# A change to a kernel

A Trainium2 kernel in raw Bass. Each change is traced through the code before it is run; then its result is given, and at the end why.

## The inputs

From the reference program:

~~~python
D_MODEL = 1024
BATCH = 1
SEQ = 1024
DEPTH = 1
DEC_BATCH = 8
DEC_SEQ = 4
PAST_LEN = 8192
PAGE_SIZE = 128
N_BRANCH = 4
BRANCH_W = D_MODEL // 2
CONV_A_W = 3
A_GROUPS = 8
RET_HEADS = 4
RET_DK = BRANCH_W // RET_HEADS
RET_DV = BRANCH_W // RET_HEADS
ROPE_BASE = 10000.0
CONV_C_W = 31
C_GROUPS = 8
ML_HEADS = 4
ML_DK = BRANCH_W // ML_HEADS
CHUNK = 128
EPS = 1e-6
N_IN = 16 * BRANCH_W + 2 * ML_HEADS + N_BRANCH * D_MODEL
kernel_name = "hybrid_gated_parallel_conv_retnet_conformer_mlstm_step"
_drawn_inputs = setup_inputs
def setup_inputs(seed: int = 0) -> dict:
    key = jax.random.key(seed)
    ks = jax.random.split(key, 24)
    W = BRANCH_W
    f32 = jnp.float32
    def nrm(k, shape, s):
        return jax.random.normal(k, shape, f32) * s
    return {
        "x_prompt": nrm(ks[0], (BATCH, SEQ, D_MODEL), 1.0),
        "x_sample": nrm(ks[1], (DEC_BATCH, DEC_SEQ, D_MODEL), 1.0),
        "state_conv_a": nrm(ks[2], (DEPTH, DEC_BATCH, CONV_A_W - 1, W), 1.0),
        "state_ret": nrm(ks[3], (DEPTH, DEC_BATCH, RET_HEADS, RET_DK, RET_DV), 0.1),
        "state_conv_c": nrm(ks[4], (DEPTH, DEC_BATCH, CONV_C_W - 1, W), 1.0),
        "state_mlstm_C": nrm(ks[5], (DEPTH, DEC_BATCH, ML_HEADS, ML_DK, ML_DK), 0.1),
        "state_mlstm_n": nrm(ks[6], (DEPTH, DEC_BATCH, ML_HEADS, ML_DK), 0.1),
        "state_mlstm_m": nrm(ks[7], (DEPTH, DEC_BATCH, ML_HEADS), 1.0),
        "norm_g": 1.0 + nrm(ks[8], (DEPTH, D_MODEL), 0.05),
        "w_in": nrm(ks[9], (DEPTH, D_MODEL, N_IN), D_MODEL ** -0.5),
        "conv_a_w": nrm(ks[10], (DEPTH, CONV_A_W, W), CONV_A_W ** -0.5),
        "conv_c_w": nrm(ks[11], (DEPTH, CONV_C_W, W), CONV_C_W ** -0.5),
        "conv_c_b": nrm(ks[12], (DEPTH, W), 0.02),
        "ln_c_g": 1.0 + nrm(ks[13], (DEPTH, W), 0.05),
        "ln_c_b": nrm(ks[14], (DEPTH, W), 0.02),
        "ret_gn_g": 1.0 + nrm(ks[15], (DEPTH, W), 0.05),
        "ml_gn_g": 1.0 + nrm(ks[16], (DEPTH, W), 0.05),
        "ml_gate_b": jnp.concatenate([nrm(ks[17], (DEPTH, ML_HEADS), 0.1),
                                      jnp.linspace(3.0, 6.0, ML_HEADS, dtype=f32)[None, :]
                                      + nrm(ks[18], (DEPTH, ML_HEADS), 0.1)], axis=-1),
        "w_br": nrm(ks[19], (DEPTH, N_BRANCH, W, D_MODEL), W ** -0.5),
        "w_out": nrm(ks[20], (DEPTH, D_MODEL, D_MODEL), D_MODEL ** -0.5),
        "final_g": 1.0 + nrm(ks[21], (D_MODEL,), 0.05),
    }
def setup_inputs(seed=0):
    import zlib
    import numpy as np
    out = dict(_drawn_inputs(seed))
    spreads = {}
    factors = {'conv_c_b': 8.0, 'ln_c_g': 5.531, 'ln_c_b': 32.543, 'ret_gn_g': 4.073, 'ml_gn_g': 3.991}
    for name, (base, spread) in spreads.items():
        noise = np.random.default_rng([zlib.crc32(name.encode()), seed]).standard_normal(out[name].shape)
        drawn = base * np.exp(spread * noise) if base else spread * noise
        out[name] = __import__('jax').numpy.asarray(drawn.astype(out[name].dtype))
    for name, factor in factors.items():
        out[name] = (out[name] * factor).astype(out[name].dtype)
    return out
~~~

## The kernel

This version passes the check below. Parts that the changes do not touch are left out, as marked.

~~~python
from contextlib import ExitStack
import concourse.bass as bass
from concourse import mybir
F32 = mybir.dt.float32
F32R = mybir.dt.float32r
ALU = mybir.AluOpType
ACT = mybir.ActivationFunctionType
P = 128
D = 1024
KD = D // P
TP, NB, TS = 1024, 8, 4
NS = NB * TS
T = TP + NS
BLK = T // 3
W = 512
HEADS = 4
CH = TP // P
EPS = 1e-6
KSCALE = float(P) ** -0.5
# ... lines 20 to 23 left out
BANKS = 6
KP = 3
V_CW, V_AW, V_CB, V_LG, V_LB, V_RG, V_MG = 0, 31, 34, 35, 36, 37, 38
NV = 39
C_ID = 0
# ... lines 29 to 32 left out
def make_plan():
# ... lines 34 to 39 left out
    def phase(group, tasks):
        first, at = len(units), 0
        for g in group:
            unit(*g)
        blocks = [(u, b) for u in range(first, len(units)) for b in range(3)]
        if not first:
            blocks[:6] = [(u, b) for b in range(3) for u in range(2)]
        for u, b in blocks:
            for half in range(2):
                plan.append(("blk", u, b, half))
                if b == 2 and half:
                    plan.append(("next",))
                plan.extend(tasks.pop(at, ()))
                at += 1
        for more in sorted(tasks):
            plan.extend(tasks[more])
    def spread(steps, start, stride):
        out = {}
        for i, s in enumerate(steps):
            out.setdefault(int(start + i * stride), []).extend(s)
        return out
    def attention(hd):
        t = [[("a", hd, 0)]]
        t += [[("b", hd, c - 1), ("a", hd, c)] for c in range(1, CH)]
        t += [[("b", hd, CH - 1), ("as", hd)], [("bs1", hd), ("pn", hd)], [("bs2", hd)],
              [("pr", hd)], [], [("pt", hd, 0)], [("pt", hd, 1)]]
        return t
    def cols(base, h):
        return ("wa", (base + h * P) // P)
    def mlstm(h):
        return [("mq", cols(5632, h), h), ("mk", cols(6144, h), h), ("mv", cols(6656, h), h), ("mo", cols(7168, h), h)]
    def ret(h):
        return [("rq", cols(2048, h), h + 4), ("rk", cols(2560, h), h + 4), ("rv", cols(3072, h), h + 4)]
    def z(hd):
        return [("z", cols(7680, hd) if hd < 4 else cols(3584, hd - 4), hd)]
    def glu(g):
        return [("cv", cols(4096, g), g), ("cg", cols(4608, g), g)]
    def branch_a(g):
        return [("ac", cols(512, g), g), ("au", cols(1024, g), g), ("ab", cols(0, g), g), ("az", cols(1536, g), g)]
    def project(n, order):
        group = []
# ... lines 81 to 96 stand in the diff
    phase(late(ret(0), z(3)) + p[:1], spread(attention(3), 0, 1.9))
    phase(p[1:], {})
    for h in range(1, 4):
        steps = attention(h + 3)
        tasks = spread(steps[:6], 0, 2)
        tasks.update(spread(steps[6:], 12, 1.3))
        phase(late(ret(h), z(h + 3)), tasks)
    p = project(1, 1)
    phase(late(glu(0), z(7)) + p[:1], spread(attention(7), 0, 1.5))
# ... lines 106 to 124 left out
    extra = []
# ... lines 126 to 146 left out
    for o in order:
        if isinstance(o, int):
            where[o] = len(full)
            full.append(splits[o])
        else:
            full.append((("wo", o[1]), ("keep", o[1])))
    for r in range(RING):
        full.append((("wo", 6 + r), ("last", r)))
    full.append((("wo", 5), ("keep", 5)))
    units = [(k, i, where[s]) for k, i, s in units]
    return units, full, plan
# ... lines 158 to 165 stand in the diff
    n, out = {"A": 0, "V": 0}, []
    for kind, _, _ in UNITS:
        for _ in range(3):
            e = FREES[kind]
            n[e] += 1
            out.append((e, n[e]))
    return out
FREED = freed_counts()
def running(kinds):
    n, out = 0, {}
    for u, (kind, _, _) in enumerate(UNITS):
# ... lines 177 to 187 left out
def hybrid_step(nc, xT, xtok, ngain, wa, wg, wi, wb, wo, vec, fg, gbias, c1, c2, decay, rot, ah, chist, m0, st,
                y, sa_p, sa_s, sc_p, sc_s, o_p, o_s, om_p, om_s):
    ctx = ExitStack()
    with ctx:
        base = -(-nc.sbuf_base // 32) * 32
        spot = [base]
        def at(name, shape, dt, offset):
            return nc.alloc_sbuf_tensor_at(name, shape, dt, offset=offset)
# ... lines 196 to 202 left out
        def sem(name):
            return ctx.enter_context(nc.semaphore(name))
        h_hi = sb("h_hi", [P, KD, T], F32R)
        h_lo = sb("h_lo", [P, KD, T], F32R)
        acc_at = spot[0]
# ... lines 208 to 210 left out
        o_lo = sb("o_lo", [P, HEADS, T], F32R)
        w_hi = [sb(f"w_hi{i}", [P, D], F32R) for i in range(RING)]
        w_lo = [sb(f"w_lo{i}", [P, D], F32R) for i in range(RING)]
        stage = [sb(f"stage{i}", [P, D]) for i in range(RING)]
        cst = sb("cst", [P, C1])
        vc = sb("vc", [P, HEADS, NV])
        eps = sb("eps", [P, 1])
        ng = sb("ng", [P, KD])
# ... lines 219 to 226 stand in the diff
        buf_at = [x_at, x_at + 12 * T]
        zs_at = spot[0]
        zs = sb("zs", [P, T])
        tab_at = spot[0]
        tab = sb("tab", [P, T])
# ... lines 232 to 237 stand in the diff
        rb = at("rb", [P, BLK], F32, sg_at)
        v1s = at("v1s", [P, P + 1], F32, o_at + 12 * T)
        kx = at("kx", [P, NB, P], F32, o_at + 28 * T)
# ... lines 241 to 249 left out
        mv = sb("mv", [P, CH + 1, 2])
# ... lines 251 to 260 left out
        cst2 = sb("cst2", [P, C2])
        assert spot[0] <= o_at
        gif = at("gif", [8, T], F32, zs_at)
# ... lines 264 to 285 left out
        gb = sb("gb", [8, 1])
# ... lines 287 to 314 left out
        bank = [ctx.enter_context(nc.psum_tensor(f"bank{i}", [P, 512], F32)) for i in range(BANKS)]
        tb = ctx.enter_context(nc.psum_tensor("tb", [P, 512], F32))
        pb = ctx.enter_context(nc.psum_tensor("pb", [P, 512], F32))
        ident = cst[:, C_ID:C_ID + P]
        nm_row = nc.dram_tensor("nm_row", [CH * HEADS, P], F32, kind="Internal").ap()
        xt_in = [sem(f"xt_in{i}") for i in range(6)]
        const_in = sem("const_in")
        w_in = [sem(f"w_in{i}") for i in range(RING)]
        hi_done = sem("hi_done")
        lo_done = sem("lo_done")
# ... lines 325 to 338 stand in the diff
        hl_pool = sem("hl_pool")
        act_step = sem("act_step")
        dve_step = sem("dve_step")
# ... lines 342 to 358 left out
        qkv_dve = sem("qkv_dve")
# ... lines 360 to 369 left out
        smp_in = sem("smp_in")
# ... lines 371 to 386 left out
        late_in = sem("late_in")
# ... lines 388 to 400 left out
        def tok(b):
            return slice(b * BLK, (b + 1) * BLK)
# ... lines 403 to 426 left out
        def walk(handlers):
            for step in PLAN:
                if step[0] in handlers:
                    handlers[step[0]](*step[1:])
# ... lines 431 to 445 left out
            def wait(self):
                self.eng.wait_ge(self.s, self.n)
        @block.sync
        def _(sp):
# ... lines 450 to 474 stand in the diff
            for i in range(9):
                r0 = i * P if i < 8 else T - P
                if i >= 2:
                    sp.wait_ge(y_sum, 2 * (i - 1))
                sp.dma_start(xr[i % 2][:, :], xtok[r0:r0 + P, :]).then_inc(xr_in[i % 2], 16)
        @block.tensor
        def _(pe):
# ... lines 482 to 517 stand in the diff
                    pe.wait_ge(olo_done, 4 * info[0] + 4)
                if n >= BANKS:
                    e, c = FREED[n - BANKS]
                    pe.wait_ge(freed[e], c)
                blk_half(u, b, 0)
            def blk_half(u, b, half):
                kind = UNITS[u][0]
                n, nk = place(u, b), (4 if kind == "p" else KD)
                a_hi, a_lo = (o_hi, o_lo) if kind == "p" else (h_hi, h_lo)
                for k in range(nk // 2 * half, nk // 2 * (half + 1)):
# ... lines 528 to 532 left out
                    mm = pe.matmul(out, lo, a_hi[:, k, tok(b)], start=False, stop=(k == nk - 1))
                if half:
                    mm.then_inc(blk_done, 1)
            def m1():
                pe.wait_ge(gate_act, 1)
                for c in range(CH + 1):
                    r = P if c < CH else NS
                    mm = pe.transpose(tb[0:r, 8 * c:8 * c + 8], gif[0:8, seg(c)], ident[0:8, 0:8])
                mm.then_inc(gate_pe, 1)
            def m3():
# ... lines 543 to 546 left out
            def m4():
# ... lines 548 to 551 left out
                pe.transpose(pb[0:4, 288:320], ff[0:NS, 32:36], ident[0:NS, 0:NS]).then_inc(gate_pe, 1)
            def m5():
                pe.wait_ge(gate_dve, 5)
                pe.matmul(tb[0:1, 0:32], cm[1][:, P - 1:P], ident[0:32, 0:32], start=True, stop=True)
                pe.matmul(tb[0:1, 32:64], ft[:, P - 1:P], ident[0:32, 0:32], start=True, stop=True).then_inc(gate_pe, 1)
            def m6():
# ... lines 558 to 561 left out
                for h in range(HEADS):
                    mm = pe.matmul(tb[:, 192 + 8 * h:200 + 8 * h], ident[0:4, h:h + 1].to_broadcast([4, P]), dms[:, :],
                                   start=True, stop=True)
                mm.then_inc(gate_pe, 1)
            def m7():
                pe.wait_ge(gate_dve, 7)
                pe.transpose(pb[:, 0:32], nm[:, :], ident[0:32, 0:32])
                for i in range(3):
                    mm = pe.transpose(pb[0:NS, 32 + 4 * i:36 + 4 * i], rs[:, i, :], ident[0:4, 0:4])
                mm.then_inc(gate_pe, 1)
            def mws():
                pe.wait_ge(gate_dve, 8)
                for h in range(HEADS):
                    mm = pe.matmul(pb[0:NS, h * NS:(h + 1) * NS], ident[0:4, h:h + 1].to_broadcast([4, NS]), rs[:, 0, :],
# ... lines 576 to 598 left out
            def b(hd, c):
                q, _, _, _ = tiles(hd)
# ... lines 601 to 616 left out
            def bs1(hd):
# ... lines 618 to 621 left out
                pe.wait_ge(smp_in, 16 * (hd + 1))
# ... lines 623 to 627 left out
            def state_half(hd, half):
                e = width(hd)
                for i in range(4):
                    out = tb[:, 129 * i:129 * i + e] if i < 3 else pb[:, 258:258 + e]
                    mm = pe.matmul(out, kx[:, 4 * half + i, :], v1s[:, 0:e], start=True, stop=True)
                mm.then_inc(upd_ready, 1)
            def bs2(hd):
                pe.wait_ge(upd_done, 2 * hd + 1)
                state_half(hd, 1)
            def pt(hd, half):
                pe.wait_ge(norm_done, hd + 1)
                if half == 0:
                    pe.wait_ge(upd_done, 2 * hd + 2)
                    for g, t in ((0, tb), (1, pb)):
                        for c in range(4):
                            mm = pe.transpose(t[:, c * P:(c + 1) * P], rt[:, 4 * g + c, 0:P], ident)
                        mm.then_inc(pt_ready, 1)
                else:
                    pe.wait_ge(pt_used, 3 * hd + 1)
                    pe.transpose(tb[:, 0:NS], rt[0:NS, CH, 0:P], ident[0:NS, 0:NS]).then_inc(pt_ready, 1)
            def ln1(b):
                pe.wait_ge(pt_used, 24)
                pe.wait_ge(ln_dve, 4 * b + 1)
                pe.matmul(tb[:, 0:BLK], ones[:, :], lnsq[:, 0, :], start=True, stop=True).then_inc(ln_pe, 1)
# ... lines 652 to 658 stand in the diff
            for i in range(9):
                s = seg(i) if i < 8 else slice(T - P, T)
                pe.wait_ge(fin_lo, i + 3)
                if i < 3:
                    for n in range(3 * NU - BANKS, 3 * NU):
                        if n % BANKS // 2 == i:
                            pe.wait_ge(freed[FREED[n][0]], FREED[n][1])
                if i >= 4:
                    pe.wait_ge(y_sum, 2 * (i - 3))
                for q in range(4):
                    out = ring[2 * (i % 4) + q // 2][:, 256 * (q % 2):256 * (q % 2) + 256]
                    for k in range(KD):
# ... lines 671 to 680 left out
                        mm = pe.matmul(out, h_lo[:, k, s], hi, start=False, stop=(k == KD - 1))
                    if q % 2:
                        mm.then_inc(y_pe, 1)
        @block.scalar
        def _(act):
            own = Chain(act, act_step)
            nxt = [0]
            def split_hi(n):
# ... lines 689 to 691 left out
                if dst[0] == "ring" and dst[1] >= RING:
                    act.wait_ge(blk_done, place(dst[1] - RING, 2) + 1)
                if dst[0] == "last":
                    act.wait_ge(blk_done, place(NU + dst[1] - RING, 2) + 1)
# ... lines 696 to 701 left out
                    act.wait_ge(acc_final, 1)
                act.activation(dst_of(dst, size)[0], stage[n % RING][:, 0:size], ACT.Copy).then_inc(hi_done, 1)
            def next_():
# ... lines 705 to 749 stand in the diff
                    act.wait_ge(sg_used, n - 1)
                act.activation(sg[n % 2][:, :], src, ACT.Sigmoid).then_inc(sg_ready, 1)
            def blk(u, b):
# ... lines 753 to 766 stand in the diff
                    if kind in ("mo", "rv") and b == 2:
                        act.wait_ge(freed["A"], FREED[n][1])
                        act.sem_inc(qkv_act, 1)
                elif kind in ("z", "az", "cz"):
                    if kind == "z" and b == 0 and 3 <= info[0] < 7:
                        act.wait_ge(qkv_dve, info[0] + 2)
                    sigmoid_to_sg(u, b, ps)
                elif kind in ("cv", "ac"):
# ... lines 775 to 777 left out
                    act.activation(cb[:, tok(b)], ps, ACT.Copy).then_inc(freed["A"], 1)
                elif kind == "cg":
                    sigmoid_to_sg(u, b, ps)
                    act.wait_ge(sg_ready, SGN[(u, b)] + 1)
                    act.sem_inc(freed["A"], 1)
                elif kind == "g":
                    m = GN[(u, b)]
                    if m >= 3:
                        act.wait_ge(gs_used, m - 2)
                    if info[1] == 0 and info[0] >= 2:
# ... lines 788 to 794 stand in the diff
                own(act.activation(ef[:, :], lf[:, :], ACT.Exp, scale=-1.0))
                own.wait()
                act.activation(ef[:, :], ef[:, :], ACT.Ln, bias=1.0).then_inc(gate_act, 1)
            def m7():
# ... lines 799 to 801 left out
            def mw(c):
                act.wait_ge(gate_dve, 9 + c)
                act.activation(wt[:, c, :, :], wt[:, c, :, :], ACT.Exp).then_inc(gate_act, 1)
            def mws():
                act.wait_ge(gate_dve, 17)
                act.activation(wts[:, :, :], wts[:, :, :], ACT.Exp).then_inc(gate_act, 1)
            def a(hd, c):
                _, ws, _ = head(hd)
# ... lines 810 to 829 left out
            def b(hd, c):
                inter, _, _ = head(hd)
# ... lines 832 to 835 left out
                if c:
                    act.activation(t1[0:r, 0:e], pb[0:r, P + 1:P + 1 + e], ACT.Copy, scale=inter(c)[0:r]).then_inc(t1_ready, 1)
# ... lines 838 to 841 left out
            def bs1(hd):
                inter, _, _ = head(hd)
# ... lines 844 to 847 left out
            def pr(hd):
                act.wait_ge(var_done, hd + 1)
                act.activation(rstd[:, :], mv[:, :, 1], ACT.Sqrt, bias=eps[:, :]).then_inc(sd_done, 1)
            def split_out(n, src, k):
                act.wait_ge(gated, n + 1)
                act.activation(o_hi[:, k, :], src[:, :], ACT.Copy).then_inc(ohi_done, 1)
            def pt(hd, half):
                if half:
                    split_out(hd, zs, hd % 4)
            def tap0(g):
# ... lines 858 to 863 left out
                for src, dst in zip(taps_of(ext[g % 2], 0, CW), halves(cc[g])):
                    act.activation(dst, src, ACT.Identity, scale=vc[:, g, V_CW:V_CW + 1],
                                   bias=vc[:, g, V_CB:V_CB + 1]).then_inc(tap0_done, 1)
# ... lines 867 to 872 left out
            def ln2(b):
                act.wait_ge(ln_pe, 2 * b + 2)
                act.activation(lnr[:, :], pb[:, 0:BLK], ACT.Sqrt, bias=eps[:, :]).then_inc(ln_act, 1)
            def ln3(g):
                act.wait_ge(ln_dve, 12 + g)
                act.activation(sl[:, :], cc[g][:, :], ACT.Sigmoid, scale=vc[:, g, V_LG:V_LG + 1],
                               bias=vc[:, g, V_LB:V_LB + 1]).then_inc(ln_act, 1)
            def blk_and_out(u, b, half):
                if not half:
                    return
                blk(u, b)
                kind, info, _ = UNITS[u]
                if b == 2 and kind in ("az", "cz"):
                    g = info[0]
                    split_out((8 if kind == "az" else 12) + g, ta if kind == "az" else cc[g], g)
            def fin_first(part):
                act.wait_ge(blk_done, place(LASTG, 2) + 1)
                act.wait_ge(acc_done, 21 + part)
# ... lines 891 to 897 stand in the diff
                next_()
            act.wait_ge(acc_final, 1)
            def fin(i):
                s = seg(i)
                act.activation(h_hi[:, :, s], acc[:, :, s], ACT.Copy).then_inc(fin_hi, 1)
            for i in range(9):
                if i + 2 < 9:
                    fin(i + 2)
# ... lines 906 to 908 left out
                act.activation(squares[:, :], yt[i % 2][:, :], ACT.Square, accum_out=ss[:, i, 0:1]).then_inc(y_sq, 1)
                act.wait_ge(y_sq, i + 1)
                act.activation(ss[:, i, 1:2], ss[:, i, 0:1], ACT.Sqrt, scale=1.0 / D, bias=eps[:, :]).then_inc(y_act, 1)
# ... lines 912 to 917 left out
        def _(pool):
            nxt = [0]
            def split_lo(n):
# ... lines 921 to 924 left out
                pool.tensor_tensor(lo, stage[n % RING][:, 0:size], hi.bitcast(F32), ALU.subtract).then_inc(lo_done, 1)
            def next_():
                if nxt[0] < NSPL:
                    split_lo(nxt[0])
# ... lines 929 to 951 stand in the diff
                pool.wait_ge(cn_final, 2 * hd + 2)
                pool.dma_start(o_p[hd], cn[hd % 2][:, :]).then_inc(cn_out[hd % 2], 16)
                if hd < 7:
                    pool.wait_ge(smp_out, 16 * (hd + 1))
                    pool.dma_start(smp[:, :, :], st[hd + 1]).then_inc(smp_in, 16)
            def split_out(n, src, k):
                pool.wait_ge(ohi_done, n + 1)
                pool.tensor_tensor(o_lo[:, k, :], src[:, :], o_hi[:, k, :].bitcast(F32), ALU.subtract).then_inc(olo_done, 1)
            def pr(hd):
# ... lines 961 to 964 left out
            def pt(hd, half):
                if half:
                    split_out(hd, zs, hd % 4)
            def blk(u, b, half):
                if not half:
                    return
                kind, info, _ = UNITS[u]
# ... lines 972 to 999 left out
            def m7():
# ... lines 1001 to 1003 left out
            def m6():
                pool.wait_ge(gate_dve, 7)
                pool.dma_start(nm_row[:, :], nm[:, :]).then_inc(nm_out, 16)
# ... lines 1007 to 1013 stand in the diff
            for i in range(2):
                pool.wait_ge(cn_out[i], 16 * 4)
                pool.wait_ge(ext_out[i], 64)
            pool.wait_ge(misc_out, 16 * 4)
        @block.vector
# ... lines 1019 to 1061 stand in the diff
            own(dve.memset(ex[:, :, :], 0.0))
            own(dve.memset(ff[:, :], 0.0))
            own(dve.memset(aa[:, :], 0.0))
# ... lines 1065 to 1068 left out
            def rotate(ps, dst, b, n):
# ... lines 1070 to 1074 left out
                TT(rb[hw:P, :], ps[hw:P, :], c, ALU.mult).then_inc(freed["V"], 1)
                own.wait()
                own(TT(dst[0:hw, :], dst[0:hw, :], rb[0:hw, :], ALU.subtract))
                dve.wait_ge(freed["V"], FREED[n][1])
                own(TT(dst[hw:P, :], dst[hw:P, :], rb[hw:P, :], ALU.add))
                own.wait()
            def blk(u, b, half):
                if not half:
                    return
                kind, info, _ = UNITS[u]
# ... lines 1085 to 1091 stand in the diff
                    dve.wait_ge(blk_done, n + 1)
                    if kind == "mk":
                        free(dve.tensor_scalar(qkv[hd % 2][:, 1, tok(b)], ps, KSCALE, None, ALU.mult))
                    else:
                        free(dve.tensor_copy(qkv[hd % 2][:, 2, tok(b)], ps))
                        if b == 2:
                            dve.wait_ge(freed["V"], FREED[n][1])
                            dve.sem_inc(qkv_dve, 1)
                elif kind in ("rq", "rk"):
                    hd = info[0]
                    dve.wait_ge(blk_done, n + 1)
                    dve.wait_ge(tab_in, 16)
                    rotate(ps, qkv[hd % 2][:, 0 if kind == "rq" else 1, tok(b)], b, n)
                    if kind == "rk" and b == 2:
                        dve.sem_inc(qkv_dve, 1)
                elif kind == "z":
# ... lines 1108 to 1111 left out
                    TT(zs[:, tok(b)], ps, sg[m % 2][:, :], ALU.mult).then_inc(sg_used, 1)
                    dve.wait_ge(sg_used, m + 1)
                    dve.sem_inc(freed["V"], 1)
                elif kind == "cg":
                    g, m = info[0], SGN[(u, b)]
                    dve.wait_ge(sg_ready, m + 1)
                    dve.wait_ge(freed["A"], FREED[n - 3][1])
# ... lines 1119 to 1130 left out
                elif kind == "au":
                    g = info[0]
                    dve.wait_ge(blk_done, n + 1)
                    dve.wait_ge(freed["A"], FREED[n - 3][1])
# ... lines 1135 to 1144 left out
                    dve.sem_inc(freed["V"], 1)
# ... lines 1146 to 1171 left out
                    dve.sem_inc(freed["V"], 1)
# ... lines 1173 to 1184 left out
                        dve.sem_inc(freed["V"], 1)
# ... lines 1186 to 1189 left out
                        dve.sem_inc(freed["V"], 1)
# ... lines 1191 to 1194 left out
            def m1():
# ... lines 1196 to 1204 left out
            def m2():
# ... lines 1206 to 1213 left out
            def m3():
# ... lines 1215 to 1221 left out
            def m4():
# ... lines 1223 to 1254 left out
            def m5():
# ... lines 1256 to 1265 left out
            def m6():
# ... lines 1267 to 1274 left out
            def m7():
# ... lines 1276 to 1290 left out
            def mw(c):
# ... lines 1292 to 1300 left out
            def mws():
# ... lines 1302 to 1372 left out
            def bs2(hd):
# ... lines 1374 to 1397 left out
            def pr(hd):
# ... lines 1399 to 1407 left out
            def pt(hd, half):
                gain = vc[:, hd % 4, (V_MG if hd < 4 else V_RG):(V_MG if hd < 4 else V_RG) + 1]
# ... lines 1410 to 1456 left out
            def ln3(g):
# ... lines 1458 to 1461 left out
                own(TT(cc[g][:, :], cc[g][:, :], sl[:, :], ALU.mult))
# ... lines 1463 to 1465 left out
                a(hd, CH)
            def fin_first(part):
                for i in range(2):
# ... lines 1469 to 1475 stand in the diff
            dve.sem_inc(acc_final, 1)
            def fin(i):
                s = seg(i)
                dve.wait_ge(fin_hi, i + 3)
                TT(h_lo[:, :, s], acc[:, :, s], h_hi[:, :, s].bitcast(F32), ALU.subtract).then_inc(fin_lo, 1)
            dve.wait_ge(late_in, 32)
            for i in range(9):
# ... lines 1483 to 1487 left out
                for q in range(2):
                    dve.wait_ge(y_pe, 2 * i + q + 1)
                    s = slice(512 * q, 512 * q + 512)
                    TT(yt[i % 2][:, s], (bank + [tb, pb])[2 * (i % 4) + q][:, :], xr[i % 2][:, s], ALU.add).then_inc(y_sum, 1)
                dve.wait_ge(y_act, i + 1)
                dve.reciprocal(ss[:, i, 1:2], ss[:, i, 1:2]).then_inc(y_rec, 1)
# ... lines 1494 to 1496 left out
                dve.scalar_tensor_tensor(yo[i % 2][:, :], yt[i % 2][:, :], ss[:, i, 1:2], fgb[:, :], ALU.mult,
                                         ALU.mult).then_inc(y_done, 1)
def _constants(np):
# ... lines 1500 to 1515 left out
    c2 = np.zeros((P, C2), f)
# ... lines 1517 to 1588 left out
~~~

## The check

Each version is built for the chip and then run in the instruction-level simulator with its race detector on. The run must end, and the outputs must be finite and agree with the reference within bounds. A version can fail by a data race, a semaphore race, a deadlock, NaN or inf, wrong values, a read of memory that it has not written, or a refusal by the build. The simulator fills memory that was never written with NaN and refuses most reads of bytes that still belong to an earlier tile.

## Change 1, to the kernel above

~~~diff
--- before.py
+++ after.py
@@ -81,16 +81,28 @@
         for j in range(KD):
             group += [("g", ("wg", n * KD + j), order, j), ("p", ("wb", n * KD + j), order, j)]
         return group
-    gates = {10: [("m1",)], 11: [("m2",)], 14: [("m3",)], 15: [("m4",)], 19: [("m5",)], 22: [("m6",)], 24: [("m7",)]}
+    gates = {16: [("m1",)], 17: [("m2",)], 20: [("m3",)], 22: [("m4",)], 25: [("m5",)], 28: [("m6",)], 30: [("m7",)]}
     for c in range(0, CH, 2):
-        gates[28 + c // 2] = [("mw", c), ("mw", c + 1)]
-    gates[32] = [("mws",)]
-    phase([("if", ("wi", 0))] + mlstm(0)[:2] + z(0) + mlstm(0)[2:], gates)
+        gates[33 + c // 2] = [("mw", c), ("mw", c + 1)]
+    gates[37] = [("mws",)]
+    for b in range(3):
+        gates.setdefault(19 + 2 * b, []).append(("renorm", b))
+    gates[3] = [("scale", 0)]
+    gates[4] = [("recip", 1)]
+    gates[7] = [("spread", 0), ("scale", 1)]
+    gates[8] = [("recip", 2)]
+    gates[9] = [("sumsq", 1)]
+    gates[11] = [("scale", 2)]
+    gates[12] = [("spread", 1)]
+    gates[13] = [("sumsq", 2)]
+    gates[15] = [("spread", 2)]
+    raw = [(k + "0", s, 0) for k, s, _ in mlstm(0)[:3]]
+    phase([("if", ("wi", 0))] + raw + z(0) + mlstm(0)[3:], gates)
     def late(group, late_unit):
         return group[:2] + late_unit + group[2:]
     for h in range(1, 4):
         if h == 1:
-            phase(mlstm(1), spread(attention(0), 1, 1.55))
+            phase(mlstm(1), spread(attention(0), 3, 1.45))
         else:
             phase(late(mlstm(h), z(h - 1)), spread(attention(h - 1), 0, 2.05))
     p = project(3, 0)
@@ -158,8 +170,11 @@
 UNITS, SPLITS, PLAN = make_plan()
 NU, NSPL = len(UNITS), len(SPLITS)
 LASTG = max(u for u in range(NU) if UNITS[u][0] == "g")
-FREES = {k: "A" for k in ("mq", "mo", "if", "rv", "cv", "cg", "ac", "g")}
-FREES |= {k: "V" for k in ("mk", "mv", "rq", "rk", "z", "au", "ab", "az", "cz", "p")}
+FREES = {k: "A" for k in ("mq", "mo", "rv", "cv", "cg", "ac", "g")}
+FREES |= {k: "V" for k in ("if", "mq0", "mk0", "mv0", "mk", "mv", "rq", "rk", "z", "au", "ab", "az", "cz", "p")}
+RAW = 4
+ROWS = [list(range(3 * g, 3 * g + 3)) for g in range(3)]
+XQ = 5
 def place(u, b):
     return 2 * b + u if u < 2 else 3 * u + b
 def freed_counts():
@@ -219,8 +234,8 @@
         ss = sb("ss", [P, 9, 2])
         x_at = spot[0]
         xt = at("xt", [P, 3, KD, BLK], F32, o_at)
-        sq = [at(f"sq{i}", [P, KD, BLK], F32, acc_at + 4 * KD * BLK * i) for i in range(2)]
-        rstd_b = at("rstd_b", [P, T], F32, acc_at + 8 * KD * BLK)
+        xq = [at(f"xq{i}", [P, D], F32, acc_at + 4 * D * i) for i in range(XQ)]
+        rstd_b = at("rstd_b", [P, T], F32, acc_at + 4 * D * XQ)
         ones = sb("ones", [P, P])
         x_at = spot[0]
         qkv = [sb(f"qkv{i}", [P, 3, T]) for i in range(2)]
@@ -232,6 +247,7 @@
         smp = sb("smp", [P, NB, P + 1])
         rt_at = spot[0]
         rt = sb("rt", [P, CH + 1, P + 1])
+        sq_out = at("sq_out", [P, D], F32, rt_at)
         sg_at = spot[0]
         sg = [sb(f"sg{i}", [P, BLK]) for i in range(2)]
         small_at = spot[0]
@@ -325,14 +341,16 @@
         blk_done = sem("blk_done")
         freed = {"A": sem("freed_by_act"), "V": sem("freed_by_dve")}
         ones_set = sem("ones_set")
+        raw_hi = sem("raw_hi")
+        raw_lo = sem("raw_lo")
+        xq_in = [sem(f"xq_in{i}") for i in range(XQ)]
         sq_done = sem("sq_done")
-        ss_done = sem("ss_done")
         sqrt_done = sem("sqrt_done")
-        hg_act = sem("hg_act")
-        half_sum = sem("half_sum")
-        hn_pool = sem("hn_pool")
+        recip_done = sem("recip_done")
+        spread_done = sem("spread_done")
+        spread_used = sem("spread_used")
         hn_dve = sem("hn_dve")
-        recip_done = sem("recip_done")
+        gif_done = sem("gif_done")
         ng_in = sem("ng_in")
         hh_done = sem("hh_done")
         hl_dve = sem("hl_dve")
@@ -450,25 +468,36 @@
             def tile(n):
                 ap = src_of(SPLITS[n][0])
                 sp.dma_start(stage[n % RING][:, 0:ap.shape[-1]], ap).then_inc(w_in[n % RING], 16)
-            for i in range(6):
+            def feature_rows(i):
                 b, k0 = i // 2, 4 * (i % 2)
                 sp.dma_start(xt[:, b, k0:k0 + 4, :], xT[b, :, k0:k0 + 4, :]).then_inc(xt_in[i], 16)
-                if i == 1:
-                    sp.dma_start(ng[:, :], ngain).then_inc(ng_in, 16)
-                    tile(0)
-                if i == 3:
-                    tile(1)
+            def token_rows(i):
+                r = P if i < CH else NS
+                if i >= XQ:
+                    sp.wait_ge(sq_done, i - XQ + 1)
+                sp.dma_start(xq[i % XQ][0:r, :], xtok[i * P:i * P + r, :]).then_inc(xq_in[i % XQ], 16)
+            sp.dma_start(ng[:, :], ngain).then_inc(ng_in, 16)
+            tile(0)
+            feature_rows(0)
+            feature_rows(1)
+            tile(1)
+            feature_rows(2)
+            feature_rows(3)
             sp.dma_start(cst[:, :], c1).then_inc(const_in, 16)
             sp.dma_start(vc[:, :, :], vec).then_inc(const_in, 16)
             sp.dma_start(m0t[:, :], m0).then_inc(const_in, 16)
             sp.dma_start(gb[:, :], gbias).then_inc(const_in, 16)
+            for i in range(3):
+                token_rows(i)
+            feature_rows(4)
+            feature_rows(5)
+            sp.dma_start(cst2[:, :], c2).then_inc(late_in, 16)
             for n in range(2, NSPL):
                 sp.wait_ge(lo_done, n - RING + 1)
                 tile(n)
                 if n == 2:
-                    sp.wait_ge(hn_dve, 3)
-                    sp.wait_ge(hn_pool, 3)
-                    sp.dma_start(cst2[:, :], c2).then_inc(late_in, 16)
+                    for i in range(3, 9):
+                        token_rows(i)
             sp.wait_ge(blk_done, 3 * NU)
             sp.wait_ge(olo_done, 16)
             sp.dma_start(fgb[:, :], fg.partition_broadcast(P)).then_inc(late_in, 16)
@@ -482,36 +511,34 @@
             def keep_busy(n):
                 for _ in range(n):
                     pe.matmul(bank[4][:, 0:P], ones[:, :], ones[:, :], start=True, stop=True)
-            def mean(b):
-                if b == 0:
-                    for i in range(2):
-                        keep_busy((12, 5)[i])
-                        pe.wait_ge(half_sum, i + 1)
-                        mm = pe.matmul(tb[:, 0:BLK], ones[:, :], sq[0][:, 4 * i, :], start=(i == 0), stop=(i == 1))
-                    mm.then_inc(ss_done, 1)
-                    return
-                for k in range(KD):
-                    if k % 4 == 0:
-                        pe.wait_ge(sq_done, 2 * b + k // 4 + 1)
-                    mm = pe.matmul((pb if b == 1 else bank[5])[:, 0:BLK], ones[:, :],
-                                   sq[b % 2][:, k, :], start=(k == 0), stop=(k == KD - 1))
-                mm.then_inc(ss_done, 1)
+            def spread(g):
+                pe.wait_ge(recip_done, g + 1)
+                if g == 0:
+                    pe.wait_ge(const_in, 64)
+                if g == 2:
+                    pe.wait_ge(spread_used, 1)
+                for j, i in enumerate(ROWS[g]):
+                    r = P if i < CH else NS
+                    mm = pe.matmul((tb, pb, tb)[g][:, j * P:j * P + r], ss[0:r, i, 1:2].to_broadcast([r, P]), ident[0:r, 0:r],
+                                   start=True, stop=True)
+                mm.then_inc(spread_done, 1)
             pe.wait_ge(ones_set, 1)
-            mean(0)
-            keep_busy(12)
-            mean(1)
-            keep_busy(14)
+            keep_busy(15)
             def blk(u, b, half):
                 kind, info, s = UNITS[u]
                 n = place(u, b)
                 if half:
+                    if u == 0:
+                        pe.wait_ge(raw_lo, 8 * b + 8)
                     blk_half(u, b, 1)
                     if n == 0:
-                        mean(2)
+                        keep_busy(5)
                     return
                 if b == 0:
                     pe.wait_ge(lo_done, s + 1)
                 if u == 0:
+                    pe.wait_ge(raw_lo, 8 * b + 4)
+                if u == RAW:
                     pe.wait_ge(hl_dve, b + 1)
                     pe.wait_ge(hl_pool, b + 1)
                 if kind == "p" and b == 0 and info[1] == 0:
@@ -652,7 +679,7 @@
             def ln2(b):
                 pe.wait_ge(ln_dve, 4 * b + 3)
                 pe.matmul(pb[:, 0:BLK], ones[:, :], lnsq[:, 0, :], start=True, stop=True).then_inc(ln_pe, 1)
-            walk({"blk": blk, "m1": m1, "m3": m3, "m4": m4, "m5": m5, "m6": m6, "m7": m7, "mws": mws,
+            walk({"blk": blk, "spread": spread, "m1": m1, "m3": m3, "m4": m4, "m5": m5, "m6": m6, "m7": m7, "mws": mws,
                   "a": a, "b": b, "as": as_, "bs1": bs1, "bs2": bs2, "pt": pt, "ln1": ln1, "ln2": ln2})
             ring = bank + [tb, pb]
             pe.wait_ge(lo_done, NSPL - 3)
@@ -705,45 +732,37 @@
                 if nxt[0] < NSPL:
                     split_hi(nxt[0])
                     nxt[0] += 1
-            def square(i):
+            def raw(i):
                 b, k0 = i // 2, 4 * (i % 2)
                 act.wait_ge(xt_in[i], 16)
-                if b == 2:
-                    act.wait_ge(ss_done, 1)
-                act.activation(sq[b % 2][:, k0:k0 + 4, :], xt[:, b, k0:k0 + 4, :], ACT.Square).then_inc(sq_done, 1)
-            def root(b):
-                act.wait_ge(ss_done, b + 1)
-                act.activation(rstd_b[:, tok(b)], (tb, pb, bank[5])[b][:, 0:BLK], ACT.Sqrt, scale=0.5,
+                for k in range(k0, k0 + 4):
+                    act.activation(h_hi[:, k, tok(b)], xt[:, b, k, :], ACT.Copy, scale=ng[:, k:k + 1]).then_inc(raw_hi, 1)
+            def sumsq(g):
+                for i in ROWS[g]:
+                    r = P if i < CH else NS
+                    act.wait_ge(xq_in[i % XQ], 16 * (i // XQ + 1))
+                    act.activation(sq_out[0:r, :], xq[i % XQ][0:r, :], ACT.Square, accum_out=ss[0:r, i, 0:1]).then_inc(sq_done, 1)
+                act.wait_ge(sq_done, 3 * g + 3)
+                act.activation(ss[:, 3 * g:3 * g + 3, 1], ss[:, 3 * g:3 * g + 3, 0], ACT.Sqrt, scale=1.0 / D,
                                bias=eps[:, :]).then_inc(sqrt_done, 1)
-            def upper(b):
-                for ready, ks in ((hn_pool, slice(0, KP)), (hn_dve, slice(KP, KD))):
-                    act.wait_ge(ready, b + 1)
+            def renorm(b):
+                act.wait_ge(blk_done, place(RAW - 1, b) + 1)
+                act.wait_ge(hn_dve, b + 1)
+                for ks in (slice(0, KP), slice(KP, KD)):
                     act.activation(h_hi[:, ks, tok(b)], xt[:, b, ks, :], ACT.Copy).then_inc(hh_done, 1)
-            def gain(b):
-                act.wait_ge(sq_done, 2 * b + 1)
-                for k in range(KP):
-                    mul = act.activation(xt[:, b, k, :], xt[:, b, k, :], ACT.Copy, scale=ng[:, k:k + 1])
-                mul.then_inc(hg_act, 1)
             act.wait_ge(ones_set, 2)
             own(act.activation(ss[:, 0, 1:2], eps[:, :], ACT.Sqrt))
-            square(0)
-            square(1)
             act.wait_ge(ng_in, 16)
-            gain(0)
             next_()
-            root(0)
-            square(2)
-            square(3)
-            gain(1)
-            upper(0)
-            root(1)
+            raw(0)
+            raw(1)
             next_()
-            square(4)
-            square(5)
-            gain(2)
-            upper(1)
-            root(2)
-            upper(2)
+            raw(2)
+            raw(3)
+            act.wait_ge(ones_set, 3)
+            sumsq(0)
+            raw(4)
+            raw(5)
             def sigmoid_to_sg(u, b, src):
                 n = SGN[(u, b)]
                 if n >= 2:
@@ -753,14 +772,10 @@
                 kind, info, _ = UNITS[u]
                 n = place(u, b)
                 ps = bank[n % BANKS][:, 0:BLK]
-                if kind in ("mk", "mv", "rq", "rk", "au", "ab", "p"):
+                if kind in ("if", "mq0", "mk0", "mv0", "mk", "mv", "rq", "rk", "au", "ab", "p"):
                     return
                 act.wait_ge(blk_done, n + 1)
-                if kind == "if":
-                    if b == 0:
-                        act.wait_ge(const_in, 64)
-                    act.activation(gif[0:8, tok(b)], ps[0:8, :], ACT.Identity, bias=gb[:, :]).then_inc(freed["A"], 1)
-                elif kind in ("mq", "mo", "rv"):
+                if kind in ("mq", "mo", "rv"):
                     hd = info[0]
                     dst = {"mq": qkv[hd % 2][:, 0], "mo": ob[hd % 2][:, :], "rv": qkv[hd % 2][:, 2]}[kind]
                     act.activation(dst[:, tok(b)], ps, ACT.Copy).then_inc(freed["A"], 1)
@@ -788,7 +803,7 @@
                         act.wait_ge(olo_done, 4 * info[0] + 4)
                     act.activation(gs[info[0]][:, tok(b)], ps, ACT.Sigmoid).then_inc(freed["A"], 1)
             def m1():
-                act.wait_ge(freed["A"], place(0, 2) + 1)
+                act.wait_ge(gif_done, 3)
                 act.sem_inc(gate_act, 1)
             def m2():
                 act.wait_ge(gate_dve, 2)
@@ -891,7 +906,7 @@
                 for i in range(2):
                     ks = slice(7 * part, 7 + part)
                     act.activation(h_hi[:, ks, seg(i)], acc[:, ks, seg(i)], ACT.Copy).then_inc(fin_hi, 1)
-            walk({"fin": fin_first, "blk": blk_and_out, "next": next_, "extra": lambda i: next_(), "m1": m1, "m2": m2, "m7": m7, "mw": mw,
+            walk({"fin": fin_first, "blk": blk_and_out, "next": next_, "extra": lambda i: next_(), "sumsq": sumsq, "renorm": renorm, "m1": m1, "m2": m2, "m7": m7, "mw": mw,
                   "mws": mws, "a": a, "b": b, "as": as_, "bs1": bs1, "pr": pr, "pt": pt, "tap0": tap0,
                   "ln1": ln1, "ln2": ln2, "ln3": ln3})
             while nxt[0] < NSPL:
@@ -929,23 +944,15 @@
                     nxt[0] += 1
             pool.memset(ones[:, :], 1.0 / W).then_inc(ones_set, 1)
             pool.memset(eps[:, :], EPS).then_inc(ones_set, 1)
-            pool.dma_start(smp[:, :, :], st[0]).then_inc(smp_in, 16)
-            def normal(b):
-                pool.wait_ge(hg_act, b + 1)
-                pool.wait_ge(recip_done, b + 1)
-                pool.tensor_tensor(xt[:, b, 0:KP, :], xt[:, b, 0:KP, :],
-                                   rstd_b[:, tok(b)].unsqueeze(1).to_broadcast([P, KP, BLK]), ALU.mult).then_inc(hn_pool, 1)
-            def lower(b):
+            pool.memset(ss[:, :, :], 1.0).then_inc(ones_set, 1)
+            def renorm(b):
                 pool.wait_ge(hh_done, 2 * b + 1)
                 pool.tensor_tensor(h_lo[:, 0:KP, tok(b)], xt[:, b, 0:KP, :], h_hi[:, 0:KP, tok(b)].bitcast(F32),
                                    ALU.subtract).then_inc(hl_pool, 1)
             next_()
-            normal(0)
-            lower(0)
             next_()
-            for b in (1, 2):
-                normal(b)
-                lower(b)
+            pool.wait_ge(xt_in[5], 16)
+            pool.dma_start(smp[:, :, :], st[0]).then_inc(smp_in, 16)
             def upd(hd):
                 pool.wait_ge(upd_done, 2 * hd + 2)
                 pool.dma_start(o_s[hd], smp[:, :, :]).then_inc(smp_out, 16)
@@ -1007,7 +1014,7 @@
                 pool.wait_ge(nm_out, 16)
                 pool.dma_start(wt[:, :, :, :].rearrange("p c h t -> p (c h t)"),
                                nm_row[:, :].rearrange("r t -> (r t)").partition_broadcast(P)).then_inc(nm_spread, 16)
-            walk({"blk": blk, "next": next_, "extra": lambda i: next_(), "m6": m6, "m7": m7, "bs2": upd, "pr": pr, "pt": pt})
+            walk({"blk": blk, "next": next_, "extra": lambda i: next_(), "renorm": renorm, "m6": m6, "m7": m7, "bs2": upd, "pr": pr, "pt": pt})
             while nxt[0] < NSPL:
                 next_()
             pool.wait_ge(smp_out, 16 * 8)
@@ -1019,43 +1026,49 @@
         def _(dve):
             own = Chain(dve, dve_step)
             TT = dve.tensor_tensor
-            def lower(b):
+            def raw(b):
+                for k in range(KD):
+                    dve.wait_ge(raw_hi, 8 * b + k + 1)
+                    dve.scalar_tensor_tensor(h_lo[:, k, tok(b)], xt[:, b, k, :], ng[:, k:k + 1], h_hi[:, k, tok(b)].bitcast(F32),
+                                             ALU.mult, ALU.subtract).then_inc(raw_lo, 1)
+            def inverse(g):
+                dve.wait_ge(sqrt_done, g + 1)
+                dve.reciprocal(ss[:, 3 * g:3 * g + 3, 1], ss[:, 3 * g:3 * g + 3, 1]).then_inc(recip_done, 1)
+            def spread_out(g):
+                dve.wait_ge(spread_done, g + 1)
+                n = sum(P if i < CH else NS for i in ROWS[g])
+                dve.tensor_copy(rstd_b[:, 3 * P * g:3 * P * g + n], (tb, pb, tb)[g][:, 0:n]).then_inc(spread_used, 1)
+                dve.wait_ge(spread_used, g + 1)
+            def recip(g):
+                inverse(g)
+                spread_out(g)
+            def scale(b):
+                for k in range(KD):
+                    own(dve.scalar_tensor_tensor(xt[:, b, k, :], xt[:, b, k, :], ng[:, k:k + 1], rstd_b[:, tok(b)], ALU.mult,
+                                                 ALU.mult))
+                own.wait()
+                dve.sem_inc(hn_dve, 1)
+            def renorm(b):
                 dve.wait_ge(hh_done, 2 * b + 2)
                 TT(h_lo[:, KP:KD, tok(b)], xt[:, b, KP:KD, :], h_hi[:, KP:KD, tok(b)].bitcast(F32),
                    ALU.subtract).then_inc(hl_dve, 1)
-            def root(b):
-                dve.wait_ge(sqrt_done, b + 1)
-                dve.reciprocal(rstd_b[:, tok(b)], rstd_b[:, tok(b)]).then_inc(recip_done, 1)
-            for i in range(2):
-                q = sq[0][:, 4 * i:4 * i + 4, :]
-                dve.wait_ge(sq_done, i + 1)
-                own(TT(q[:, 0:2, :], q[:, 0:2, :], q[:, 2:4, :], ALU.add))
-                own.wait()
-                TT(q[:, 0, :], q[:, 0, :], q[:, 1, :], ALU.add).then_inc(half_sum, 1)
+                if b == 2:
+                    dve.wait_ge(hl_dve, 3)
+                    dve.wait_ge(hl_pool, 3)
+                    sample_zeros()
             dve.wait_ge(ng_in, 16)
-            root(0)
-            for b in range(3):
-                dve.wait_ge(recip_done, b + 1)
-                dve.wait_ge(xt_in[2 * b], 16)
-                dve.wait_ge(xt_in[2 * b + 1], 16)
-                for k in range(KP, KD):
-                    own(dve.scalar_tensor_tensor(xt[:, b, k, :], xt[:, b, k, :], ng[:, k:k + 1], rstd_b[:, tok(b)], ALU.mult,
-                                                 ALU.mult))
-                own.wait()
-                dve.sem_inc(hn_dve, 1)
-                lower(b)
-                if b < 2:
-                    root(b + 1)
+            raw(0)
+            raw(1)
+            inverse(0)
+            raw(2)
+            spread_out(0)
             dve.wait_ge(const_in, 64)
-            dve.wait_ge(hl_dve, 3)
-            dve.wait_ge(hl_pool, 3)
             def sample_zeros():
                 own(dve.memset(v1s[:, :], 0.0))
                 own(dve.memset(kx[:, :, :], 0.0))
                 own.wait()
                 own(dve.memset(v1s[0:NS, P:P + 1], 1.0))
                 own.wait()
-            sample_zeros()
             own(dve.memset(v1[:, P:P + 1], 1.0))
             own(dve.memset(qm[:, :], 0.0))
             own(dve.memset(gg[:, :, :], 0.0))
@@ -1085,7 +1098,22 @@
                 n = place(u, b)
                 ps = bank[n % BANKS][:, 0:BLK]
                 free = lambda ins: ins.then_inc(freed["V"], 1)
-                if kind in ("if", "mq", "mo", "rv", "cv", "ac", "g"):
+                if kind in ("mq", "mo", "rv", "cv", "ac", "g"):
+                    return
+                if kind in ("if", "mq0", "mk0", "mv0"):
+                    dve.wait_ge(blk_done, n + 1)
+                    r = rstd_b[:, tok(b)]
+                    if kind == "if":
+                        free(TT(gif[0:8, tok(b)], ps[0:8, :], r[0:8], ALU.mult))
+                        dve.wait_ge(freed["V"], FREED[n][1])
+                        dve.tensor_scalar(gif[0:8, tok(b)], gif[0:8, tok(b)], gb[:, :], None, ALU.add).then_inc(gif_done, 1)
+                    elif kind == "mk0":
+                        free(dve.scalar_tensor_tensor(qkv[0][:, 1, tok(b)], ps, KSCALE, r, ALU.mult, ALU.mult))
+                    else:
+                        free(TT(qkv[0][:, 0 if kind == "mq0" else 2, tok(b)], ps, r, ALU.mult))
+                    if kind == "mv0" and b == 2:
+                        dve.wait_ge(freed["V"], FREED[n][1])
+                        dve.sem_inc(qkv_dve, 1)
                     return
                 if kind in ("mk", "mv"):
                     hd = info[0]
@@ -1469,7 +1497,7 @@
                     ks = slice(7 * part, 7 + part)
                     dve.wait_ge(fin_hi, 2 * part + i + 1)
                     TT(h_lo[:, ks, seg(i)], acc[:, ks, seg(i)], h_hi[:, ks, seg(i)].bitcast(F32), ALU.subtract).then_inc(fin_lo, 1)
-            walk({"fin": fin_first, "blk": blk, "m1": m1, "m2": m2, "m3": m3, "m4": m4, "m5": m5, "m6": m6, "m7": m7, "mw": mw, "mws": mws,
+            walk({"fin": fin_first, "blk": blk, "recip": recip, "scale": scale, "renorm": renorm, "m1": m1, "m2": m2, "m3": m3, "m4": m4, "m5": m5, "m6": m6, "m7": m7, "mw": mw, "mws": mws,
                   "a": a, "b": b, "as": as_, "bs1": bs1, "bs2": bs2, "pn": pn, "pr": pr, "pt": pt, "tap": tap,
                   "ln0": ln0, "ln1": ln1, "ln2": ln2, "ln3": ln3})
             own.wait()
~~~

### Trace

1. Hunks in order.
 - Plan: gates shift (m1 at 16, mws at 37). New steps are `scale`, `recip`, `spread`, `sumsq` and `renorm`. The first group becomes if, mq0, mk0, mv0, z, mo; attention(0) starts at 3.
 - FREES: `if` and the three raw kinds free by DVE. RAW=4, ROWS, XQ=5.
 - Buffers: five `xq` and `rstd_b` at `acc_at`; `sq_out` at `rt_at`.
 - Semaphores: raw_hi, raw_lo, xq_in[5], spread_done, spread_used, gif_done come in; ss_done, hg_act, half_sum, hn_pool go.
 - SP: new load order, `token_rows`, early `cst2`.
 - PE: `spread` into tb, pb, tb in place of `mean`; raw_lo waits on unit 0; hl waits move to unit 4.
 - ACT: `raw`, `sumsq`, `renorm`; `if` leaves ACT; m1 waits on gif_done.
 - Pool: third memset, of `ss`, incrementing `ones_set`; `normal` goes.
 - DVE: raw, inverse, spread_out, scale, renorm; raw-unit evacuation; sample_zeros inside renorm(2).

2. Plan indices. The blocks run (0,0) at 0-1, (1,0) at 2-3, (0,1) at 4-5, (1,1) at 6-7, (0,2) at 8-9, (1,2) at 10-11, (2,0) at 12-13, (2,1) at 14-15, (2,2) at 16-17, (3,0..2) at 18-23, z at 24-29, mo at 30-35. `next` follows 9 and 11. Banks: n=0..5 need no release; n=6 waits on FREED[0].

3. Do FREED counts survive units 0 and 1 interleaving? The list is built in 3u+b order, but the first six entries are all V, numbered 1..6, and `place` gives DVE evacuation order 0..5. Entry n is V n+1. Closed by `"if", "mq0", "mk0", "mv0"` all sitting in V.

4. Can the opening deadlock? DVE runs raw(0), raw(1), `inverse(0)`, raw(2), then `spread_out(0)`, which waits for PE's spread(0) at index 7. PE needs raw_lo 4, 8, 12, 16 before that, all from raw(0) and raw(1). `inverse(0)` needs sqrt_done 1, from ACT's sumsq(0), which comes after raw(3) and needs only rows 0..2, loaded without a wait. This part progresses.

5. DVE stops in recip(1) at index 4 until PE reaches index 12. PE's (0,2) needs raw_lo 20 and 24, from raw(2) in the prelude. PE's (2,0) needs V>=1, given by DVE's block (0,0) at index 1. It also needs its weight split, for which ACT waits on block (0,2) only. spread(1) needs recip_done 2, hence sumsq(1), at ACT index 9. That needs rows 3,4,5; row 5 waits for sq_done 1. recip(2) at index 8 waits for PE index 15; (2,1) is n=7 and needs V 2, met at DVE index 3. sumsq(2) sits at ACT index 13, after the split that needs blk_done 6. No cycle appears.

6. Are the xq slots reused safely? Row 8 takes slot 3 after sq_done 4, so rows 0..3 have been read. Row 5 takes slot 0 and its reader waits `16 * (i // XQ + 1)` = 32. Closed.

7. Are tb and pb clean? spread(2) reuses tb after `pe.wait_ge(spread_used, 1)`. m1 writes tb only after gate_act 1, which follows gif_done 3, and that DVE block (index 9) comes after recip(2) has waited for spread_used 3. Closed. Coverage of rstd_b: groups give 0..383, 384..767, 768..1055; tok(1) is 352..703, read after recip(1). Closed.

8. Ownership of the raw tiles: ACT's renorm rewrites h_hi after `place(RAW - 1, b) + 1` blocks and hn_dve, and unit 4 waits for both hl semaphores. For row group 8, partitions 32..127 of `ss` need defined values before Sqrt; the new memset to 1.0 supplies them, and `act.wait_ge(ones_set, 3)` stands before `sumsq(0)`. That orders the memset against sumsq.

9. Is anything else on `ss` earlier than that wait? Pool now runs three memsets in sequence: `ones`, `eps`, then `pool.memset(ss[:, :, :], 1.0).then_inc(ones_set, 1)`. On ACT the unchanged opening is `act.wait_ge(ones_set, 2)` followed by `own(act.activation(ss[:, 0, 1:2], eps[:, :], ACT.Sqrt))`. The value 2 is reached when the eps memset completes. It says nothing about the third memset.

10. So the ACT instruction writes column [0,1] of `ss` on all 128 partitions while Pool's memset writes all of `ss`, that same element included. Does some other wait order them? Pool waits on nothing between the memsets, and ACT has no wait between its ones_set 2 and the write. The wait for 3 comes only after raw(3), too late for the first write. Reversed order is not forced either: Pool does not wait for act_step. The Trainium skill says engines are independent and unsynchronised access to one memory is a real hazard. Before the change no Pool memset touched `ss`, so waiting for 2 sufficed. Two writes to the same bytes from two engines have no order. The eventual values would be right, since Sqrt overwrites column 1 later, but the access pair is a race nonetheless.

11. Remaining places. `sq_out` is written by consecutive ACT instructions without a wait; the skill calls ACT's queue strict FIFO, and whether the detector objects is not settled by that, so it is only a possibility. The DVE memsets of `qm`, `gg`, `ex`, `ff`, `aa` now come before xt is retired, where earlier they followed the hl waits; most of their placements are in left-out lines, so no claim is made. v1s and kx, which lie in the xt range, are cleared only after hl_dve 3 and hl_pool 3 in renorm(2). `sq_out` is 4096 bytes inside rt's 9*129*4 = 4644. The `spread` operands are F32 in SBUF with output in a single bank, which is legal.

12. Weighing: the queues make progress, and the arithmetic (raw product times rstd, gate bias added afterwards, KSCALE kept) agrees with normalising first. The certain fault is the write of `ss[:, 0, 1:2]` by ACT beside Pool's memset of `ss`, at the very start and with the insufficient threshold 2. It is met before any value could go wrong, so a data race is the forecast.

Verdict before the run: it fails with a data race (chance of passing: 6 in 100).

### Result

The version failed with a data race.

~~~text
RaceCondition: Single-core race (core 0)
WRITE(ss_64) without proper synchronization with prior op WRITE(ss_64) which is Pool instruction #7, but this WRITE is only synchronized with Pool instructions through #6.
Prior Instruction I-13242 :  PL Memset out=[dt.float32@ss_64_set:[[18, 128], [1, 18]]] mode=Const constant=1065353216  update:S[ones_set]++1
Current Instruction I-11210 : ACT Activation wait:S[ones_set]>=2 out=[dt.float32@ss_64_set+1:[[18, 128], [1, 1]]] in=[dt.float32@eps_62_set:[[1, 128], [1, 1]], 0, 1, 0] func=ActivationFunctionType.Sqrt  update:S[act_step]++1
~~~

## Trying a fix

Steps 9 and 10 found this fault. Prior write I-13242 is Pool's third memset, of `ss`; current write I-11210 is ACT's Sqrt into `ss[:, 0, 1:2]`, whose wait `ones_set` >= 2 reaches Pool #6 only, not #7. That opening wait must count all three memsets.

~~~diff
--- before.py
+++ after.py
@@ -751,5 +751,5 @@
                 for ks in (slice(0, KP), slice(KP, KD)):
                     act.activation(h_hi[:, ks, tok(b)], xt[:, b, ks, :], ACT.Copy).then_inc(hh_done, 1)
-            act.wait_ge(ones_set, 2)
+            act.wait_ge(ones_set, 3)
             own(act.activation(ss[:, 0, 1:2], eps[:, :], ACT.Sqrt))
             act.wait_ge(ng_in, 16)
~~~

At 3 all three memsets are complete, so the Sqrt and every later ACT access of `ss` follow Pool's write. Pool waits on nothing before those memsets, so the larger count cannot deadlock, and the later wait for 3 becomes redundant. The remaining risk is a fault hidden by this early stop: the consecutive writes of `sq_out` on ACT, or the earlier DVE memsets whose placements are left out. A pass is more likely than not. Chance of passing: 73 in 100.

The patched version failed with a data race.

~~~text
RaceCondition: Single-core race (core 0)
WRITE(sq_out_79) without proper synchronization with prior op WRITE(sq_out_79) which is Activation instruction #20, but this WRITE is only synchronized with Activation instructions through #0.
Prior Instruction I-11238 : ACT Activation wait:S[xq_in0]>=16 out=[dt.float32@sq_out_79_set:[[1024, 128], [1, 1024]], dt.float32@ss_64_set:[[18, 128], [1, 1]]] in=[dt.float32@xq0_66_set:[[1024, 128], [1, 1024]], 0, 1, 0] func=ActivationFunctionType.Square  update:S[sq_done]++1
Current Instruction I-11240 : ACT Activation wait:S[xq_in1]>=16 out=[dt.float32@sq_out_79_set:[[1024, 128], [1, 1024]], dt.float32@ss_64_set+2:[[18, 128], [1, 1]]] in=[dt.float32@xq1_67_set:[[1024, 128], [1, 1024]], 0, 1, 0] func=ActivationFunctionType.Square  update:S[sq_done]++1
~~~

### A second try, on top of the first

The run shows that the first fault is gone and another one that it hid now shows. Both writes to `sq_out` are ACT Squares of `sumsq(0)`: I-11238 squares `xq0` for row group 0, and I-11240 squares `xq1` for row group 1. The current one waits only for `xq_in1` >= 16, a load, so it is synchronised with Activation instructions through #0 while the prior write is #20. Change 1 gave all nine row groups one scratch tile, and `sumsq` waits for `sq_done` only after each group of three. Step 11 left this open. Queue order does not satisfy the check; each Square needs the preceding one's completion. A wait for `sq_done` of at least `i` supplies it and keeps the single tile, whereas separate tiles would need more space.

~~~diff
--- before.py
+++ after.py
@@ -741,4 +741,6 @@
                 for i in ROWS[g]:
                     r = P if i < CH else NS
+                    if i:
+                        act.wait_ge(sq_done, i)
                     act.wait_ge(xq_in[i % XQ], 16 * (i // XQ + 1))
                     act.activation(sq_out[0:r, :], xq[i % XQ][0:r, :], ACT.Square, accum_out=ss[0:r, i, 0:1]).then_inc(sq_done, 1)
~~~

Row group `i` now follows exactly `i` completed Squares, so every rewrite of `sq_out` is ordered. Those increments come from earlier ACT instructions, whose loads do not depend on the waiting one, so no deadlock arises. The waits for 3, 6 and 9 still guard each Sqrt, and `sqrt_done` carries the last write to DVE. The risk left is another hidden overlap, likely in the early DVE memsets or the shifted gate steps. A pass remains somewhat likelier. Chance of passing: 72 in 100.

The patched version passed the check.

The run confirms both waits together; the patched version was not run on a chip. The waits cure both faults and keep the whole change. No printed line reads `sq_out`, so the second wait changes no value that is used; it orders two writes of one engine's in-order queue as the check asks. The new wait gives up the overlap of consecutive Squares within a group of three. At `i` = 3 and 6 it adds nothing, since `act.wait_ge(sq_done, 3 * g + 3)` already stands before the next group. The redundant wait for `ones_set` 3 before `sumsq(0)` stays. No printed line shows another place to mend.

## Why change 1 failed

The rule, from the code and the first message, is that, where nothing else orders the two accesses, a wait must count the increment of the last conflicting writer. Before the change no Pool memset touched `ss`, so 2 covered `eps`, the one thing the warm-up needed.

The second rule comes from the second run. Two ACT writes to the same bytes need a completion wait or an explicit drain between them to satisfy the check, even where nothing reads the bytes, as with `sq_out`. The rule does not extend to TensorE matmuls of one row tile: the matmuls of `keep_busy` rewrite `bank[4][:, 0:P]` with no wait between them, and the patched version passes. The old `square` wrote a different part of `sq` in each of its first four calls, and its last two waited for `ss_done`.

On a chip the two engines of the first pair are unsynchronised, as the Trainium skill says, so the order of the writes is open. The values would be likely unharmed: the ACT result only warms Sqrt, and `sumsq(0)` rewrites `ss[:, 0:3, 1]` after a wait for 3.

The trace in hindsight. The forecast was right. Steps 9 and 10 decided it, and the first try bore them out.

The doubt of step 11 about consecutive writes to `sq_out` was a second fault, hidden until the opening pair was ordered. Strict FIFO order on ACT did not satisfy the detector. Step 12 counted one certain fault and left this one as a possibility. Step 11's remark on the order of the DVE memsets rests on printed lines; only where most of those buffers lie is left out. The patched version leaves that order as it is and passes.

To carry over. When a change adds a memset that increments an existing semaphore, check every consumer that touches the newly set buffer, a throw-away warm-up instruction included, for a wait that counts the new increment, or for another wait that orders it after the memset. When it adds a scratch output that several ACT instructions rewrite, check for a completion wait between the rewrites, although they share one queue.
